# A change to a kernel

A Trainium2 kernel in Tile. Each change is traced through the code before it is run; then its result is given, and at the end why.

## The inputs

From the reference program:

~~~python
D_MODEL = 1024
BATCH = 1
SEQ = 256
DEPTH = 2
EPS = 1e-6
MLA_HEADS = 8
MLA_Q_LORA = 256
MLA_KV_LORA = 128
MLA_NOPE = 128
MLA_ROPE = 64
MLA_V = 128
MLA_QK = MLA_NOPE + MLA_ROPE
MLA_IN = MLA_Q_LORA + MLA_KV_LORA + MLA_ROPE
ROPE_THETA = 10000.0
Q_BLOCK = 128
MLSTM_HEADS = 8
MLSTM_V = D_MODEL // MLSTM_HEADS
MLSTM_QK = MLSTM_V // 2
MLSTM_QK_TOT = MLSTM_HEADS * MLSTM_QK
MLSTM_V_TOT = MLSTM_HEADS * MLSTM_V
MLSTM_IN = 2 * MLSTM_QK_TOT + MLSTM_V_TOT + D_MODEL + 2 * MLSTM_HEADS
MLSTM_CHUNK = 64
CONV_W = 4
GATE_CAP = 15.0
D_FF = 7 * D_MODEL // 2
N_EXPERTS = 8
TOP_K = 2
N_EVEN = (DEPTH + 1) // 2
N_ODD = DEPTH // 2
kernel_name = 'hybrid_mla_mlstm_moe_trunk'
~~~

The reference program's inputs, by name, type and shape:

~~~text
x: float32 [1, 256, 1024]
positions: int32 [1, 256]
norm_mix: float32 [2, 1024]
norm_ffn: float32 [2, 1024]
final_norm: float32 [1024]
mla_w_in: float32 [1, 1024, 448]
mla_q_norm: float32 [1, 256]
mla_w_qb: float32 [1, 256, 1536]
mla_kv_norm: float32 [1, 128]
mla_w_kvb: float32 [1, 128, 2048]
mla_w_out: float32 [1, 1024, 1024]
mlstm_w_in: float32 [1, 1024, 3088]
mlstm_conv_w: float32 [1, 4, 1024]
mlstm_conv_b: float32 [1, 1024]
mlstm_gate_b: float32 [1, 16]
mlstm_head_norm: float32 [1, 1024]
mlstm_w_out: float32 [1, 1024, 1024]
ffn_w_gate: float32 [1, 1024, 3584]
ffn_w_up: float32 [1, 1024, 3584]
ffn_w_down: float32 [1, 3584, 1024]
moe_router: float32 [1, 1024, 8]
moe_w_gate: float32 [1, 8, 1024, 3584]
moe_w_up: float32 [1, 8, 1024, 3584]
moe_w_down: float32 [1, 8, 3584, 1024]
~~~

## The kernel

This version passes the check below. Parts that the changes do not touch are left out, as marked.

~~~python
from contextlib import ExitStack
from functools import partial
import numpy as np
import concourse.bass as bass
import concourse.tile as tile
from concourse import mybir
from concourse.masks import make_identity
from concourse._compat import with_exitstack
F32 = mybir.dt.float32
F32R = mybir.dt.float32r
BF16 = mybir.dt.bfloat16
I32 = mybir.dt.int32
AF = mybir.ActivationFunctionType
OP = mybir.AluOpType
AX = mybir.AxisListType
P = 128
S = 256
NT = S // P
D = 1024
KB = D // P
EPS = 1e-6
HEADS = 8
Q_LORA, KV_LORA, NOPE, ROPE, VD = 256, 128, 128, 64, 128
QK = NOPE + ROPE
MLA_IN = Q_LORA + KV_LORA + ROPE
DFF = 3584
NCH = DFF // 512
NE = 8
MASKED = -1e30
SHIFT = 1000.0
TWO_PI = 6.283185307179586
NB_RAW = 10
NB_HI = 4
NB_LO = 4
AHEAD = 3
PUT_OFF = "put off"
# ... lines 37 to 43 stand in the diff
        m, e = np.frexp(rest)
        piece = float(np.ldexp(np.floor(m * 2**bits), e - bits))
        parts.append(piece)
        rest -= piece
    parts.append(float(np.float32(rest)))
    return parts
@with_exitstack
def trunk(ctx: ExitStack, tc: tile.TileContext, out, rope_inv, x, positions, norm_mix, norm_ffn,
          final_norm, mla_w_in, mla_q_norm, mla_w_qb, mla_kv_norm, mla_w_kvb, mla_w_out, mlstm_w_in,
          mlstm_w_gates, mlstm_conv_w, mlstm_conv_b, mlstm_gate_b, mlstm_head_norm, mlstm_w_out, ffn_w_gate,
          ffn_w_up, ffn_w_down, moe_w_gate, moe_w_up, moe_w_down, router_rows):
    nc = tc.nc
    one = ctx.enter_context(tc.tile_pool(name="one", bufs=1))
    weights = ctx.enter_context(tc.tile_pool(name="weights", bufs=1))
    big = ctx.enter_context(tc.tile_pool(name="big", bufs=1))
    work = ctx.enter_context(tc.tile_pool(name="work", bufs=2))
    psum = ctx.enter_context(tc.tile_pool(name="psum", bufs=1, space=bass.MemoryType.PSUM))
    count = [0]
    def uniq(name):
        count[0] += 1
        return f"{name}_{count[0]}"
    def const(shape, dtype, name):
        return one.tile(shape, dtype, name=name, tag=name)
    def bigt(shape, dtype, name):
        return big.tile(shape, dtype, name=uniq(name), tag="big", bufs=6)
    SINGLE = {"junk", "oh", "slots", "act0", "act1", "hid0", "hid1"}
    SHARED = {"lat": "hid", "qr": "act", "rope_u": "ye_hi", "rope_v": "ye_lo", "pr": "act", "pT": "hid", "conv": "hid",
# ... lines 71 to 77 stand in the diff
        if tag in turn:
            tag += str(turn[tag])
            turn[tag[:-1]] ^= both[0]
        return work.tile(shape, dtype, name=uniq(name), tag=tag, bufs=2 if tag not in SINGLE else 1)
    def ps(tag, shape, dtype=F32):
        return psum.tile(shape, dtype, name=uniq("ps_" + tag), tag=tag, bufs=4)
    def load(src, shape, key=None):
        if key in early:
            return early.pop(key)
        n = int(np.prod(shape[1:]))
        t = weights.tile([P, 2048], F32, name=uniq("raw"), tag="raw", bufs=NB_RAW)
        v = t[:, :n]
        if len(shape) == 3:
            v = v.rearrange("p (k c) -> p k c", k=shape[1])
        nc.sync.dma_start(v, src)
        return v
    early = {}
    put_off = []
    held = []
    chores = []
    begun = [False]
    def load_early(src, key):
        early[key] = bigt([P] + list(src.shape[1:]), F32, "early")
        nc.gpsimd.dma_start(early[key], src)
    def load_parts(e, c, i, tiles):
        early[e, c, i] = tiles
        for n, t in enumerate(tiles):
            nc.sync.dma_start(t, moe_w_down[e, 2 * c + i, :, n // 2, n % 2 * 512:(n % 2 + 1) * 512])
    class Stream:
        def __init__(self):
            self.items, self.ready, self.later, self.at = [], [], [], 0
        def piece(self, src, shape, use, after=None, key=None):
# ... lines 110 to 116 stand in the diff
                return split(v[:, 2 * j:2 * j + 2] if shape[1] == 4 else v[:, j], sub)
            self.items.append((partial(get, 0), lambda w: use(0, w), None))
            self.items.append((partial(get, 1), lambda w: use(1, w), after))
        def fill(self, upto, sub=nc.vector):
            while len(self.ready) < upto and self.at + len(self.ready) < len(self.items):
                self.ready.append(self.items[self.at + len(self.ready)][0](sub))
        def soon(self, n, f):
            self.later.append([n, f])
        def run(self):
            while self.at < len(self.items):
                last = len(self.items) - LAST
                self.fill(min(AHEAD + 1, last - self.at + 1) if self.at < last else AHEAD + 1)
                _, use, after = self.items[self.at]
                use(self.ready.pop(0))
                self.at += 1
# ... lines 132 to 138 left out
    def split(v, sub=nc.vector):
        vs = v if isinstance(v, list) else [v]
        shape = [P, 2, 512] if isinstance(v, list) else list(v.shape)
        n = int(np.prod(shape[1:]))
        hi = weights.tile([P, 1024], F32R, name=uniq("whi"), tag="whi", bufs=NB_HI)[:, :n]
        lo = weights.tile([P, 1024], F32R, name=uniq("wlo"), tag="wlo", bufs=NB_LO)[:, :n]
        if len(shape) == 3:
            hi = hi.rearrange("p (k c) -> p k c", k=shape[1])
            lo = lo.rearrange("p (k c) -> p k c", k=shape[1])
        if chores and begun[0]:
            chores.pop(0)()
        with ExitStack() as order:
            if held:
                for ins in held.pop(0):
                    order.enter_context(tc.issue_after(ins))
            for i, part in enumerate(vs):
                h, l = (hi[:, i], lo[:, i]) if isinstance(v, list) else (hi, lo)
                nc.scalar.copy(h, part)
                if sub == PUT_OFF:
                    put_off.append(partial(nc.vector.tensor_sub, l, part, h.bitcast(F32)))
                elif sub:
                    sub.tensor_sub(l, part, h.bitcast(F32))
        return hi, lo
    def mm3(o, l, r, start, stop):
        nc.tensor.matmul(o, l[0], r[0], start=start, stop=False)
        nc.tensor.matmul(o, l[0], r[1], start=False, stop=False)
        nc.tensor.matmul(o, l[1], r[0], start=False, stop=stop)
    def mm3s(terms):
        for o, l, r, start, _ in terms:
            nc.tensor.matmul(o, l[0], r[0], start=start, stop=False)
# ... lines 169 to 174 stand in the diff
    xv = x.rearrange("o (b p) d -> p (o b) d", p=P)
    nc.sync.dma_start(xs[:, 0], xv[:, 0])
    nc.sync.dma_start(xs[:, 1], xv[:, 1])
    PACKS = [("pack0", [(norm_mix[0:1].rearrange("l (b p) -> (l b) p", p=P), 8)]),
             ("pack1", [(mla_q_norm.rearrange("l (b p) -> (l b) p", p=P), 2), (mla_kv_norm, 1)]),
             ("pack2", [(norm_ffn.rearrange("l (b p) -> (l b) p", p=P), 16),
                        (norm_mix[1:2].rearrange("l (b p) -> (l b) p", p=P), 8),
                        (mlstm_conv_w.rearrange("o w (b p) -> (o w b) p", p=P), 32),
                        (mlstm_conv_b.rearrange("o (b p) -> (o b) p", p=P), 8),
                        (mlstm_head_norm.rearrange("o (b p) -> (o b) p", p=P), 8)])]
# ... lines 185 to 187 left out
    def load_pack(i, queue):
        name, parts = PACKS[i]
        n = sum(rows for _, rows in parts)
        pack = tmp([n, P], F32, name)
        at_row = 0
        for src, rows in parts:
            queue.dma_start(pack[at_row:at_row + rows], src)
            at_row += rows
        packs.append((pack, n))
    load_pack(0, nc.scalar)
    pos_i = tmp([NT, P], I32, "pos_i")
    nc.gpsimd.dma_start(pos_i, positions.rearrange("o (b p) -> (o b) p", p=P))
    inv = const([P, ROPE // 2], F32, "inv")
    nc.scalar.dma_start(inv, rope_inv.to_broadcast([P, ROPE // 2]))
    raw_in = [load(mla_w_in[i], [P, 4, MLA_IN]) for i in range(2)]
    load_pack(1, nc.sync)
    raw_qb = [load(mla_w_qb[0, k * P:(k + 1) * P], [P, HEADS * QK]) for k in range(2)]
    raw_kvb = load(mla_w_kvb[0], [P, HEADS * (NOPE + VD)])
    load_pack(2, nc.sync)
    gate_b = const([P, 2 * HEADS], F32, "gate_b")
    nc.gpsimd.dma_start(gate_b, mlstm_gate_b.to_broadcast([P, 2 * HEADS]))
    onesb = const([P, P], BF16, "onesb")
    nc.vector.memset(onesb, 1.0)
    def keep_warm(n):
        p = ps("b", [P, 512])
        for _ in range(n):
            nc.tensor.matmul(p, onesb, onesb[:, None, :].to_broadcast([P, 4, P]), start=True, stop=True)
    keep_warm(5)
    identb = const([P, P], BF16, "identb")
    nc.gpsimd.tensor_copy(identb, ident)
    tables = const([P, 512], F32, "tables")
    maskq = tables[:, 0:192].bitcast(BF16).rearrange("p (a c) -> p a c", a=3)
    masks = tables[:, 192:384].bitcast(BF16).rearrange("p (a c) -> p a c", a=3)
    for m, sign in ((maskq, 1), (masks, -1)):
        nc.gpsimd.memset(m, 0.0)
        for b in (0, 2):
            nc.gpsimd.affine_select(out=m[:, b], in_=m[:, b], compare_op=OP.is_ge, fill=MASKED, base=0,
                                    pattern=[[-sign, P]], channel_multiplier=sign)
    upto = tables[:, 384:512]
    nc.gpsimd.memset(upto, 1.0)
    nc.gpsimd.affine_select(out=upto, in_=upto, compare_op=OP.is_ge, fill=0.0, base=0,
                            pattern=[[1, P]], channel_multiplier=-1)
    ones = const([P, P], F32, "ones")
    nc.gpsimd.memset(ones, 1.0)
    beforeb = const([P, P], BF16, "beforeb")
    nc.gpsimd.memset(beforeb, 1.0)
    nc.gpsimd.affine_select(out=beforeb, in_=beforeb, compare_op=OP.is_gt, fill=0.0, base=0,
                            pattern=[[1, P]], channel_multiplier=-1)
    earlier = const([P, NE, NE], F32, "earlier")
    nc.gpsimd.memset(earlier, 1.0)
    nc.gpsimd.affine_select(out=earlier, in_=earlier, compare_op=OP.is_gt, fill=0.0, base=0,
                            pattern=[[1, NE], [-1, NE]], channel_multiplier=0)
    R = 32 + HEADS
    gg = const([P, NT, R], F32, "gg")
# ... lines 242 to 247 stand in the diff
    def to_columns(i, c0):
        pack, n = packs[i]
        p = ps("b", [P, n])
        nc.tensor.transpose(p, pack, ident[:n, :n])
        nc.vector.tensor_copy(col[:, c0:c0 + n], p)
    def gain(i):
        return col[:, i:i + 1]
    def rsqrt_steps(ssq, scales, name):
        n = ssq.shape[1]
        v = tmp([P, n], F32, name + "_v")
        y = tmp([P, n], F32, name + "_y")
        t = tmp([P, n], F32, name + "_t")
        yi = y.bitcast(I32)
        steps = [partial(nc.vector.tensor_scalar, v[:, a:b], ssq[:, a:b], 1.0 / width, EPS, op0=OP.mult, op1=OP.add)
                 for a, b, width in scales]
        steps += [partial(nc.vector.tensor_scalar, yi, v.bitcast(I32), 1, None, op0=OP.logical_shift_right),
                  partial(nc.vector.tensor_scalar, yi, yi, -1.0, float(0x5F3759DF), op0=OP.mult, op1=OP.add)]
        each = [slice(i, i + 1) for i in range(n)]
        if n <= NT:
            steps.append(partial(nc.vector.tensor_scalar, v, v, -0.5, None, op0=OP.mult))
        for _ in range(3):
            if n <= NT:
                steps += [partial(nc.vector.scalar_tensor_tensor, t[:, c], y[:, c], v[:, c], y[:, c],
                                  op0=OP.mult, op1=OP.mult) for c in each]
                steps += [partial(nc.vector.scalar_tensor_tensor, y[:, c], t[:, c], 1.5, y[:, c],
                                  op0=OP.add, op1=OP.mult) for c in each]
            else:
                steps += [partial(nc.vector.scalar_tensor_tensor, t, y, -0.5, y, op0=OP.mult, op1=OP.mult),
                          partial(nc.vector.tensor_mul, t, t, v),
                          partial(nc.vector.scalar_tensor_tensor, y, t, 1.5, y, op0=OP.add, op1=OP.mult)]
        return y, steps
    def rsqrt_pool(ssq, width, name):
        v, y, t = (tmp(list(ssq.shape), F32, name + part) for part in ("_v", "_y", "_t"))
        yi = y.bitcast(I32)
        nc.vector.tensor_scalar(v, ssq, 1.0 / width, EPS, op0=OP.mult, op1=OP.add)
        nc.vector.tensor_scalar(yi, v.bitcast(I32), 1, None, op0=OP.logical_shift_right)
        nc.vector.tensor_scalar(yi, yi, -1.0, float(0x5F3759DF), op0=OP.mult, op1=OP.add)
        nc.gpsimd.tensor_scalar(v, v, -0.5, None, op0=OP.mult)
        for _ in range(3):
            nc.gpsimd.tensor_mul(t, y, v)
            nc.gpsimd.tensor_mul(t, t, y)
            nc.gpsimd.tensor_scalar(t, t, 1.5, None, op0=OP.add)
            nc.gpsimd.tensor_mul(y, y, t)
        return y
    def rsqrt(ssq, scales, name):
        y, steps = rsqrt_steps(ssq, scales, name)
# ... lines 294 to 296 left out
    def square_sum(src, acc):
        junk = tmp([P, 1024], BF16, "junk")[:, :int(np.prod(src.shape[1:]))]
        nc.scalar.activation(junk, src, AF.Square, accum_out=acc)
    class Turned:
        def __init__(self, gain0):
            self.gain0, self.p = gain0, {}
        def turn(self, b, h):
            for k in range(4 * h, 4 * h + 4):
                if b == 0 and k % 2 == 0:
                    self.p[k // 2] = ps("a", [P, 2, S])
                nc.tensor.transpose(self.p[k // 2][:, k % 2, b * P:(b + 1) * P], xs[:, b, k * P:(k + 1) * P], ident)
        def parts(self, h):
            if h == 0:
                self.pair = bigt([P, KB, S], F32R, "xT_hi"), bigt([P, KB, S], F32R, "xT_lo")
            for k in (4 * h, 4 * h + 2, 4 * h + 1, 4 * h + 3):
                last = gain_split(self.pair[0][:, k:k + 1], self.pair[1][:, k:k + 1], self.p[k // 2][:, k % 2:k % 2 + 1],
                           self.gain0 + k)
            held[:] = [[(), last], [(), held[-1] if held else (), last, last]][h]
        def done(self, b, h):
            if h == 1:
                for bb in range(NT):
                    self.turn(bb, b)
                self.parts(b)
# ... lines 320 to 323 left out
        def rsqrt(self, name):
            return rsqrt(self.ssq, [(0, NT, D)], name)
    def gain_split(hi, lo, t, i):
        n = t.shape[1]
        for j in range(n):
            first = nc.scalar.activation(hi[:, j], t[:, j], AF.Copy, scale=gain(i + j))
            second = nc.vector.scalar_tensor_tensor(lo[:, j], t[:, j], gain(i + j), hi[:, j].bitcast(F32),
                                                    op0=OP.mult, op1=OP.subtract)
        return first.ins, second.ins
    def tok(pair, k, b):
        return pair[0][:, k, b * P:(b + 1) * P], pair[1][:, k, b * P:(b + 1) * P]
    def at(pair, *idx):
        return pair[0][idx], pair[1][idx]
    def add_to_x(p, b, h):
        nc.vector.tensor_add(xs[:, b, h * 512:(h + 1) * 512], p, xs[:, b, h * 512:(h + 1) * 512])
    def in_order():
        return tc.manual_schedule(engines={nc.tensor.engine, nc.vector.engine, nc.scalar.engine})
    class Out:
        def __init__(self, w, done=None):
            self.w, self.done = w, done
            self.acc = {(b, h): ps("b", [P, 512]) for b in range(NT) for h in range(2)}
        def weights(self, i):
            raw = load(self.w[i], [P, 2, D])
            return [split(raw[:, kk]) for kk in range(2)]
        def rows(self, i, pair, wps=None, between={}):
# ... lines 349 to 392 left out
    sin = const([P, NT, ROPE // 2], F32, "sin")
    cos = const([P, NT, ROPE // 2], F32, "cos")
# ... lines 395 to 397 left out
    for part in _parts_of_two_pi():
# ... lines 399 to 401 left out
    rx, more = rsqrt_steps(ssq, [(0, NT, D)], "mix0")
    steps += more
    def step(n=1):
        for _ in range(min(n, len(steps))):
# ... lines 406 to 438 left out
    nc.scalar.activation(cos, turns, AF.Sin, scale=-1.0, bias=half_pi)
# ... lines 440 to 468 left out
    r, more = rsqrt_steps(ssq, [(0, NT, Q_LORA), (NT, 2 * NT, KV_LORA)], "lat")
# ... lines 470 to 472 left out
    scale = QK ** -0.5
# ... lines 474 to 544 left out
    def heads_out(h2):
# ... lines 546 to 555 left out
        hi = tmp([P, 2, S], F32R, "hT_hi")
        lo = tmp([P, 2, S], F32R, "hT_lo")
# ... lines 558 to 560 left out
    for half in range(2):
# ... lines 562 to 585 left out
        for b in range(NT):
            p = ps("a", [P, 4, VD])
            mm3(p, tok(cT, 2, b), at(wkv4, slice(None), slice(None), slice(NOPE, NOPE + VD)), True, True)
            nc.scalar.activation(vt[:, b, half * 512:(half + 1) * 512].rearrange("p (h c) -> p h c", h=4), p, AF.Copy,
                                 scale=r[:, 2 + b:3 + b])
# ... lines 591 to 622 left out
    def dot(acc, a, b):
        junk = tmp([P, 1024], BF16, "junk")
# ... lines 625 to 630 left out
    x_wr = const([P, NT, NE], F32, "x_wr")
    piece = []
# ... lines 633 to 641 left out
    class Chunk:
        def __init__(self, aT, r, nb, wg, wu, wd, c, down, before):
# ... lines 644 to 646 left out
            for which, w in enumerate((wg, wu)):
                p = [ps("a", [P, 512]) for _ in range(nb)]
                for i in range(2):
                    raw = load(w[c, i], [P, 4, 512])
# ... lines 651 to 656 left out
                for b in range(nb):
# ... lines 658 to 661 left out
                    else:
                        hid = tmp([P, 512], F32, "hid")
# ... lines 664 to 667 left out
        def transposed(self, tags=("hT_hi", "hT_lo")):
            self.parts = parts = []
            for b in range(self.nb):
# ... lines 671 to 673 left out
                hi = tmp([P, 4, P], F32R, tags[0])
                lo = tmp([P, 4, P], F32R, tags[1])
# ... lines 676 to 678 left out
        def finish(self, i):
            raw = load(self.wd[2 * self.c + i], [P, 2, D])
# ... lines 681 to 690 left out
        for kk, h, b in order:
# ... lines 692 to 721 left out
    def by_channel(piece):
        p2 = [ps("a", [P, 2, S]) for _ in range(2)]
        for i in range(2):
            raw = load(mlstm_w_in[piece, i], [P, 4, 512])
# ... lines 726 to 733 left out
    def convolved(c, p):
        src = tmp([P, S], F32, "qks")
        nc.vector.tensor_mul(src, p, rb)
        cv = tmp([P, S], F32, "conv")
        nc.scalar.activation(cv, src, AF.Identity, scale=gain(COL_CW + 3 * 8 + c), bias=gain(COL_CB + c))
# ... lines 739 to 749 left out
    G = 2 * HEADS
# ... lines 751 to 757 left out
    gl = const([P, NT, G], F32, "gl")
# ... lines 759 to 765 left out
    nc.scalar.activation(gl, gl, AF.Tanh, scale=1.0 / 15.0)
    nc.vector.tensor_scalar(gl, gl, 15.0, None, op0=OP.mult)
    lf = const([P, NT, HEADS], F32, "lf")
    nc.scalar.activation(lf, gl[:, :, HEADS:], AF.Exp, scale=-1.0)
    nc.scalar.activation(lf, lf, AF.Ln, bias=1.0)
# ... lines 771 to 774 left out
    nF = const([P, NT, HEADS], F32, "nF")
# ... lines 776 to 783 left out
    Mr = tmp([R, S], F32, "Mr")
    nc.vector.tensor_tensor_scan(Mr, gr, gr, 0.0, op0=OP.max, op1=OP.max)
    nM = tmp([R, 3, P], F32R, "nM")
    for blocks, src in ((slice(0, 2), Mr), (slice(2, 3), Mr[:, P:])):
        n = src.shape[1] // P
        src = src.rearrange("p (a c) -> p a c", a=n)
# ... lines 790 to 795 left out
    floor = const([P, NT, HEADS], F32, "floor")
# ... lines 797 to 800 left out
    def by_token(c0):
        pv = [ps("a", [P, 512]) for _ in range(NT)]
        for i in range(2):
            raw = load(mlstm_w_in[c0 // 512, i], [P, 4, 512])
# ... lines 805 to 828 left out
    for h in range(HEADS):
# ... lines 830 to 838 left out
        part = slice((h % 2) * 64, (h % 2) * 64 + 64)
        qh, kh = qk[part, h // 2], qk[part, 4 + h // 2]
        nc.tensor.matmul(s[:, 0:2], kh[:, :P], qh, start=True, stop=True)
        nc.tensor.matmul(s[:, 2], kh[:, P:], qh[:, P:], start=True, stop=True)
        nc.vector.scalar_tensor_tensor(wts[h // 4][:, h % 4], s, 0.125, ex, op0=OP.mult, op1=OP.mult)
# ... lines 844 to 846 left out
    for h in range(HEADS):
# ... lines 848 to 853 left out
        nc.vector.scalar_tensor_tensor(dh, n[:, :, VD], -1.0, floor[:, :, h], op0=OP.mult, op1=OP.max)
# ... lines 855 to 857 left out
        hm.append(wt[:, 0:2])
# ... lines 859 to 864 left out
    og = bigt([P, NT, D], F32, "og")
    for h in range(2):
        pv = by_token(2048 + h * 512)
        for b in range(NT):
            nc.scalar.activation(og[:, b, h * 512:(h + 1) * 512], pv[b], AF.Sigmoid, scale=rx[:, b:b + 1])
    for e, c, i in EARLY[:3]:
        load_early(moe_w_down[e, 2 * c + i], (e, c, i))
    x_gain = bigt([P, NT, D], F32, "x_gain")
    ssq_h = const([P, 2, NT], F32, "ssq_h")
    lg = const([P, NT, NE], F32, "lg")
    gt = tmp([P, NT, NE, NE], F32, "gt")
    eq = tmp([P, NT, NE, NE], F32, "eq")
    rank = const([P, NT, NE], F32, "rank")
    sel = const([P, NT, NE], BF16, "sel")
    slot = const([P, NT, NE], F32, "slot")
    slots = tmp([P, S], F32, "slots")
    nc.gpsimd.iota(slots, pattern=[[1, S]], base=-int(SHIFT), channel_multiplier=0,
                   allow_small_or_imprecise_dtypes=True)
    gains = []
    for h in range(2):
        gains.append(tmp([P, 512], F32, ("ye_hi", "ye_lo")[h]))
        nc.gpsimd.dma_start(gains[h], norm_ffn[1:2, h * 512:(h + 1) * 512].to_broadcast([P, 512]))
    def times_gain(b, h):
        part = slice(h * 512, (h + 1) * 512)
        nc.vector.tensor_mul(x_gain[:, b, part], xs[:, b, part], gains[h])
    def square(b, h):
        square_sum(xs[:, b, h * 512:(h + 1) * 512], ssq_h[:, h, b:b + 1])
    def compare():
        full = [P, NE, NE]
        for b in range(NT):
            other = lg[:, b][:, None, :].to_broadcast(full)
            mine = lg[:, b][:, :, None].to_broadcast(full)
            nc.vector.tensor_tensor(gt[:, b], other, mine, op=OP.is_gt)
            nc.vector.tensor_tensor(eq[:, b], other, mine, op=OP.is_equal)
            nc.vector.tensor_mul(eq[:, b], eq[:, b], earlier)
        nc.vector.tensor_add(gt, gt, eq)
        nc.vector.tensor_reduce(rank, gt, axis=AX.X, op=OP.add)
        nc.vector.tensor_scalar(sel, rank, 2.0, None, op0=OP.is_lt)
    l_rows = ps("a", [2 * NE, S])
    def logit_rows(i, pair):
        for j in range(2):
            k = 2 * i + j
            for n in range(2):
                nc.tensor.matmul(l_rows, wo_pair[:, k].rearrange("p a e -> p (a e)"), pair[n][:, j],
                                 start=k + n == 0, stop=k == KB - 1 and n == 1)
        if i < HEADS // 2 - 1:
            return
        l_sb.append(tmp([2 * NE, S], F32, "ohT"))
        nc.scalar.copy(l_sb[0], l_rows)
    l_sb, l_p, pp = [], [], []
    def logits():
        l_p.append(ps("a", [P, NT, 2, NE]))
        for b in range(NT):
            nc.tensor.transpose(l_p[0][:, b].rearrange("p a c -> p (a c)"), l_sb[0][:, b * P:(b + 1) * P],
                                ident[:2 * NE, :2 * NE])
        nc.vector.tensor_add(lg, x_wr, l_p[0][:, :, 0])
        nc.vector.tensor_add(lg, lg, l_p[0][:, :, 1])
        compare()
    def places():
        pp.append(ps("a", [P, 3, NE]))
        p = pp[0]
        nc.tensor.matmul(p[:, 0], beforeb, sel[:, 0], start=True, stop=True)
        nc.tensor.matmul(p[:, 1], onesb, sel[:, 0], start=True, stop=False)
        nc.tensor.matmul(p[:, 1], beforeb, sel[:, 1], start=False, stop=True)
        nc.tensor.matmul(p[:, 2], onesb, sel[:, 0], start=True, stop=False)
        nc.tensor.matmul(p[:, 2], onesb, sel[:, 1], start=False, stop=True)
        nc.vector.scalar_tensor_tensor(slot, sel, -SHIFT, p[:, 0:2], op0=OP.mult, op1=OP.add)
        ohs.append(one_hot(0, 0))
        two_best()
    ohs = []
    is1 = const([P, NT, NE], F32, "is1")
    is2 = const([P, NT, NE], F32, "is2")
    top = const([P, 2, NT], F32, "top")
# ... lines 938 to 943 stand in the diff
        nc.vector.tensor_scalar(is1, rank, 0.0, None, op0=OP.is_equal)
# ... lines 945 to 958 stand in the diff
        square(b, h)
    out_mlstm = Out(mlstm_w_out, to_experts)
    while chores:
        chores.pop(0)()
    ys = []
    for h2 in range(HEADS // 2):
        t = ps("a", [P, 2, S])
        y = tmp([P, 2, NT, VD], F32, "y")
        for j in range(2):
            h = 2 * h2 + j
            for b in range(NT):
                nc.vector.scalar_tensor_tensor(y[:, j, b], hm[h][:, b], r[:, 2 * h + b:2 * h + b + 1],
                                               og[:, b, h * VD:(h + 1) * VD], op0=OP.mult, op1=OP.mult)
                nc.tensor.transpose(t[:, j, b * P:(b + 1) * P], y[:, j, b], ident)
        late = h2 == HEADS // 2 - 1
        hi = tmp([P, 2, S], F32R, "ye_hi" if late else "hT_hi")
        lo = tmp([P, 2, S], F32R, "ye_lo" if late else "hT_lo")
        gain_split(hi, lo, t, COL_HN + 2 * h2)
        ys.append((hi, lo))
        if h2:
            logit_rows(h2 - 1, ys[h2 - 1])
        if h2 == 1:
            out_mlstm.rows(0, ys[0])
    tokens, act, hid, hT, acc, frow = {}, {}, {}, {}, {}, []
    def expert_chunk(e, c):
# ... lines 984 to 1006 stand in the diff
            frow.append(bigt([P, D], F32, "frow"))
# ... lines 1008 to 1014 stand in the diff
                nc.tensor.transpose(t[:, j], h[:, j * P:(j + 1) * P], ident)
            hi = tmp([P, 4, P], F32R, "hT_hi")
            lo = tmp([P, 4, P], F32R, "hT_lo")
# ... lines 1018 to 1033 stand in the diff
        ye = []
        for h in range(2):
            hi = tmp([P, 512], F32R, "ye_hi")
            nc.scalar.copy(hi, acc[h])
            ye.append([hi])
        for h in range(2):
            lo = tmp([P, 512], F32R, "ye_lo")
            nc.vector.tensor_sub(lo, acc[h], ye[h][0].bitcast(F32))
            ye[h].append(lo)
        for h in range(2):
            for b in range(NT):
                moe.soon(1 + h, partial(scatter, e, h, b, ye[h]))
    def last_down(e, c):
        tiles, ye = [], []
        def get(h, kk, sub):
# ... lines 1049 to 1058 stand in the diff
            if h == 0:
                lo = tmp([P, 512], F32R, "ye_lo")
                nc.vector.tensor_sub(lo, acc[h], hi.bitcast(F32))
                ye.append((hi, lo))
            else:
                scattered(0, ye[0])
                scattered(1, (hi,))
        def scattered(h, ye):
            for b in range(NT):
                scatter(e, h, b, ye)
                to_final_norm(b, h)
        for h in range(2):
            for kk in range(2):
                moe.items.append((partial(get, h, kk), partial(use, h, kk), partial(half_summed, h) if kk else None))
    halves = [slice(0, 512), slice(512, 1024)]
    fin = []
    def to_final_norm(b, h):
        if not fin:
            fin.append(bigt([P, NT, D], F32, "fin"))
            fin.append([tmp([P, 2], F32, "fin_s") for _ in range(NT)])
        nc.scalar.activation(tmp([P, 512], BF16, "oh"), xs[:, b, halves[h]], AF.Square, accum_out=fin[1][b][:, h:h + 1])
        if h == 0:
            nc.gpsimd.tensor_mul(fin[0][:, b, halves[h]], xs[:, b, halves[h]], frow[0][:, halves[h]])
    def final_norm_out():
        ov = out.rearrange("o (b p) d -> p (o b) d", p=P)
        for b in range(NT):
            ssq, xg = fin[1][b], fin[0]
            both = tmp([P, 1], F32, "fin_b")
            nc.vector.tensor_add(both, ssq[:, 0:1], ssq[:, 1:2])
            r = rsqrt(both, [(0, 1, D)], "fin")
            nc.scalar.activation(xg[:, b, halves[0]], xg[:, b, halves[0]], AF.Copy, scale=r)
            nc.vector.scalar_tensor_tensor(xg[:, b, halves[1]], xs[:, b, halves[1]], r, frow[0][:, halves[1]],
                                           op0=OP.mult, op1=OP.mult)
            for part in halves:
                nc.sync.dma_start(ov[:, b, part], xg[:, b, part])
    def scatter(e, h, b, ye):
        ohT = tokens[e][1]
        p = ps("b", [P, 512])
        for n, part in enumerate(ye):
# ... lines 1098 to 1104 stand in the diff
            expert_chunk(e, c)
            if e + c:
                expert_down(*((e, c - 1) if c else (e - 1, NCH - 1)))
    expert_down(NE - 1, NCH - 1)
    last_down(NE - 1, NCH - 1)
    for e, c, i in EARLY[3:]:
        load_early(moe_w_down[e, 2 * c + i], (e, c, i))
    first = out_mlstm.weights(HEADS // 2 - 3)
    region = ExitStack()
    region.enter_context(in_order())
    nearly = out_mlstm.weights(HEADS // 2 - 2)
    out_mlstm.rows(HEADS // 2 - 3, ys[-3], first, {4: partial(logit_rows, HEADS // 2 - 1, ys[-1]), 6: logits})
    last = out_mlstm.weights(HEADS // 2 - 1)
    out_mlstm.rows(HEADS // 2 - 2, ys[-2], nearly, {2: places})
    moe.fill(1)
    out_mlstm.rows(HEADS // 2 - 1, ys[-1], last, {4: partial(moe.fill, 2, PUT_OFF)})
    load_parts(0, NCH - 2, 1, [tmp([P, 512], F32, tag) for tag in ("ye_hi", "ye_lo", "ye_hi", "ye_lo")])
    moe.fill(3, PUT_OFF)
    def their_weights():
        nc.gpsimd.tensor_mul(top[:, 1], top[:, 1], norm[0])
        nc.scalar.activation(top[:, 0], top[:, 1], AF.Sigmoid, scale=-1.0)
        nc.scalar.activation(top[:, 1], top[:, 1], AF.Sigmoid)
        nc.scalar.activation(warm, top[:, 1], AF.Silu)
    def combine_weights():
        for b in range(NT):
# ... lines 1130 to 1135 stand in the diff
        for b in range(NT):
            nc.tensor.transpose(t[:, b * P:(b + 1) * P], oh[:, b], ident)
        nc.scalar.copy(ohT, t)
        return ohT
    def scales(oh):
        p = ps("a", [P, 1])
        for b in range(NT):
            nc.tensor.matmul(p, oh[:, b], norm[0][:, b:b + 1], start=b == 0, stop=b == NT - 1)
        scale = tmp([P, 1], F32, "scale")
# ... lines 1145 to 1160 stand in the diff
    tokens[0] = [pair, None, None]
    ssq = tmp([P, NT], F32, "moe_s")
    nc.vector.tensor_add(ssq, ssq_h[:, 0], ssq_h[:, 1])
# ... lines 1164 to 1181 stand in the diff
    rv = nc.values_load(over[0:1, 0:1], min_val=0, max_val=1)
    xg = bigt([P, KB, P], F32, "xg")
    with tc.If(rv > 0):
        for e in range(NE):
            oh = one_hot(e, P)
            ohT, scale = by_slot(oh, F32), scales(oh)
            for k4 in range(2):
                nc.vector.tensor_copy(xg[:, 4 * k4:4 * k4 + 4], gathered(oh, k4))
            acc = [ps("b", [P, 512]) for _ in range(2)]
            for c in range(NCH):
                gu = []
                for w in (moe_w_gate[e], moe_w_up[e]):
                    p = ps("a", [P, 512])
                    for i in range(2):
                        raw = load(w[c, i], [P, 4, 512])
                        for kk in range(4):
                            nc.tensor.matmul(p, xg[:, 4 * i + kk], raw[:, kk], start=i + kk == 0, stop=i + kk == 4)
                    gu.append(p)
                a = tmp([P, 512], F32, "act")
                nc.scalar.activation(a, gu[0], AF.Silu, scale=scale)
                hid = tmp([P, 512], F32, "hid")
                nc.vector.scalar_tensor_tensor(hid, gu[1], scale, a, op0=OP.mult, op1=OP.mult)
                t = ps("a", [P, 4, P])
                for j in range(4):
                    nc.tensor.transpose(t[:, j], hid[:, j * P:(j + 1) * P], ident)
                hT = tmp([P, 4, P], F32, "hT_hi")
                nc.vector.tensor_copy(hT, t)
                for i in range(2):
                    raw = load(moe_w_down[e, 2 * c + i], [P, 2, D])
                    for h in range(2):
                        for kk in range(2):
                            j = 2 * i + kk
                            nc.tensor.matmul(acc[h], hT[:, j], raw[:, kk, h * 512:(h + 1) * 512],
                                             start=c == 0 and j == 0, stop=c == NCH - 1 and j == 3)
            for h in range(2):
                ye = tmp([P, 512], F32, "ye_hi")
                nc.scalar.copy(ye, acc[h])
                for b in range(NT):
                    p = ps("a", [P, 512])
                    nc.tensor.matmul(p, ohT[:, b * P:(b + 1) * P], ye, start=True, stop=True)
                    xo = xs[:, b, h * 512:(h + 1) * 512]
                    nc.vector.scalar_tensor_tensor(xo, p, cw[:, b, e:e + 1], xo, op0=OP.mult, op1=OP.add)
# ... lines 1224 to 1229 left out
def _by_rows(w, n):
    w = np.asarray(w)
    return w.reshape(w.shape[:-2] + (-1, n, P, w.shape[-1])).swapaxes(-3, -2)
def _by_chunks(w):
    w = np.asarray(w)
    w = w.reshape(w.shape[:-2] + (2, 4, P, -1, 512))
    lead = w.ndim - 5
    return w.transpose(tuple(range(lead)) + tuple(lead + a for a in (3, 0, 2, 1, 4)))
def _laid_out(inputs):
    gates = np.asarray(inputs["mlstm_w_in"])[0, :, 3072:]
    out = {name: inputs[name] for name in _AS_THEY_ARE}
    out.update(mla_w_in=_by_rows(inputs["mla_w_in"][0], 4), mla_w_out=_by_rows(inputs["mla_w_out"][0], 2),
               mlstm_w_in=_by_chunks(np.asarray(inputs["mlstm_w_in"])[0, :, :3072]),
               mlstm_w_gates=gates.reshape(KB, P, 2 * HEADS).swapaxes(0, 1), mlstm_w_out=_by_rows(inputs["mlstm_w_out"][0], 2),
               ffn_w_gate=_by_chunks(inputs["ffn_w_gate"][0]), ffn_w_up=_by_chunks(inputs["ffn_w_up"][0]),
               ffn_w_down=_by_rows(inputs["ffn_w_down"][0], 2), moe_w_gate=_by_chunks(inputs["moe_w_gate"][0]),
               moe_w_up=_by_chunks(inputs["moe_w_up"][0]), moe_w_down=_by_rows(inputs["moe_w_down"][0], 2))
    return {name: np.ascontiguousarray(a) for name, a in out.items()}
def kernel(**inputs):
# ... lines 1249 to 1254 left out
    args = {"rope_inv": nc.dram_tensor("rope_inv_dram", inv.shape, F32, kind="ExternalInput").ap()}
    for name, a in _laid_out(inputs).items():
        arrays[f"{name}_dram"] = a
        args[name] = nc.dram_tensor(f"{name}_dram", a.shape, mybir.dt.from_np(a.dtype), kind="ExternalInput").ap()
    rows = np.ascontiguousarray(np.swapaxes(inputs["moe_router"][0], 0, 1))
    arrays["router_rows_dram"] = rows
    args["router_rows"] = nc.dram_tensor("router_rows_dram", rows.shape, F32, kind="ExternalInput").ap()
    args["out"] = nc.dram_tensor("out_dram", (1, S, D), F32, kind="ExternalOutput").ap()
# ... lines 1263 to 1266 left out
~~~

## The check

Each version is built for the chip and then run in the instruction-level simulator with its race detector on. The run must end, and the outputs must be finite and agree with the reference within bounds. A version can fail by a data race, a semaphore race, a deadlock, NaN or inf, wrong values, a read of memory that it has not written, or a refusal by the build. The simulator fills memory that was never written with NaN and refuses most reads of bytes that still belong to an earlier tile. Tile gives a tile its slot at its first write; tiles of one tag take their slots in the order in which the code first writes them, while other ready work may be reordered; a deadlock over slots is found when the kernel is built. The race detector takes semaphore waits and drains, with what follows from them, as order. Queue order serves between TensorE's matmuls and transposes, except in the row-tile case below; on another engine it does not order a compute instruction's write after an earlier compute instruction's read, whatever the distance. It also counts as data races, when nothing orders them, two engines on one PSUM bank and 32-partition quadrant, reads included; two matmuls from different row tiles of one tiling mode into one bank and quadrant; and two Pool instructions in which different Q7 cores both read or both write the same 16 partitions, the cores being counted from each operand's start partition. A wait on an engine's compute instruction covers its earlier compute instructions. Most reads of SBUF or PSUM bytes last written under another tensor's name are refused, padding included.

## Change 1, to the kernel above

~~~diff
--- before.py
+++ after.py
@@ -37,7 +37,12 @@
 LAST = 10
 T_LAG = 2
 T_LAST = 1
-EARLY = (4, 0, 0), (4, 0, 1), (0, 1, 1), (6, 0, 0)
+EARLY = (0, 2, 0), (0, 2, 1), (0, 3, 0), (0, 3, 1)
+WIDE = (True, False, True, False, True, False, True, False)
+N = 64
+def _ranks():
+    wide, narrow = [iter(r) for r in (range(sum(WIDE)), range(sum(WIDE), len(WIDE)))]
+    return [next(wide if w else narrow) for w in WIDE]
 def _parts_of_two_pi():
     parts, rest = [], TWO_PI
     for bits in (8, 8, 8):
@@ -71,7 +76,7 @@
               "qks": "act", "y": "hid", "pack0": "hT_hi", "pack1": "hT_lo", "pack2": "ye_hi", "pos_i": "oh",
               "pos_f": "slots", "ang": "ohT", "turns": "ohT", "gt": "oh", "eq": "ohT", "raw_g": "ohT", "rg": "ohT",
               "kr": "ohT", "cx": "oh", "rows": "hT_hi", "rb": "slots", "g_rows": "oh", "nM": "ye_hi", "gr": "ohT",
-              "Mr": "ohT"}
+              "Mr": "ohT", "oh_r": "junk"}
     turn, both = {"act": 0, "hid": 0}, [1]
     def tmp(shape, dtype, name):
         tag = SHARED.get(name, name)
@@ -110,7 +115,7 @@
             raw = []
             def get(j, sub):
                 if not raw:
-                    raw.append(load(src, shape, key))
+                    raw.append(load(None if key in early else src(), shape, key))
                 v = raw[0]
                 if isinstance(v, list):
                     return [w.rearrange("p a c -> p (a c)") for w in split(v[2 * j:2 * j + 2], sub)]
@@ -169,6 +174,11 @@
             nc.tensor.matmul(o, l[1], r[0], start=False, stop=False)
         for o, l, r, _, stop in terms:
             nc.tensor.matmul(o, l[0], r[1], start=False, stop=stop)
+    def mm2s(terms):
+        for o, l, r, start, _ in terms:
+            nc.tensor.matmul(o, l, r[0], start=start, stop=False)
+        for o, l, r, _, stop in terms:
+            nc.tensor.matmul(o, l, r[1], start=False, stop=stop)
     ident = const([P, P], F32, "ident")
     make_identity(nc, ident)
     xs = const([P, NT, D], F32, "xs")
@@ -242,6 +252,9 @@
     nc.gpsimd.memset(gg, 0.0)
     pick = const([R, HEADS], F32R, "pick")
     nc.gpsimd.tensor_add(pick, ident[:R, :HEADS], ident[:R, 32:32 + HEADS])
+    by_place = const([P, NE], F32, "by_place")
+    for n, rank_there in enumerate(_ranks()):
+        nc.gpsimd.memset(by_place[:, n:n + 1], float(rank_there))
     half_pi = const([P, 1], F32, "half_pi")
     nc.gpsimd.memset(half_pi, TWO_PI / 4)
     col = const([P, NCOL], F32, "col")
@@ -938,6 +951,14 @@
     tt = const([P, NT, NE], F32, "tt")
     cw = const([P, NT, NE], F32, "cw")
     most = const([P, 1], F32, "most")
+    cnt = one.tile([P, NT, NE], F32, name="cnt", tag="lf")
+    few = one.tile([P, 4, NE], F32, name="few", tag="gl")
+    place = one.tile([P, NE, NE], F32, name="place", tag="cos")
+    slot_at = one.tile([P, NT, NE], F32, name="slot_at", tag="nF")
+    cw_at = one.tile([P, NT, NE], F32, name="cw_at", tag="floor")
+    ids = one.tile([P, NE], I32, name="ids", tag="x_wr")
+    twice = one.tile([P, N], F32, name="twice", tag="sin")
+    nc.gpsimd.tensor_add(twice, ident[:, :N], ident[:, N:])
     over = const([1, 1], I32, "over")
     warm = const([P, NT], F32, "warm")
     def two_best():
@@ -945,14 +966,59 @@
         nc.vector.tensor_scalar(is2, rank, 1.0, None, op0=OP.is_equal)
         nc.vector.tensor_reduce(top[:, 0], lg, axis=AX.X, op=OP.max)
         nc.vector.tensor_mul(tt, lg, is2)
-        nc.vector.tensor_reduce(most, pp[0][:, 2], axis=AX.X, op=OP.max)
+        nc.vector.tensor_copy(cnt[:, 0], pp[0][:, 2])
+        nc.vector.tensor_copy(cnt[:, 1], pp[0][:, 2])
         nc.vector.tensor_reduce(top[:, 1], tt, axis=AX.X, op=OP.add)
-        nc.vector.tensor_scalar(over, most[0:1], float(P), None, op0=OP.is_gt)
         nc.vector.tensor_sub(top[:, 1], top[:, 1], top[:, 0])
     def one_hot(e, base):
         oh = tmp([P, NT, P], F32, "oh")
         for b in range(NT):
             nc.vector.tensor_scalar(oh[:, b], slots[:, base:base + P], slot[:, b, e:e + 1], None, op0=OP.is_equal)
+        return oh
+    def expert_places():
+        nc.vector.memset(cnt[:, 1, 0:1], SHIFT)
+        full = [P, NE, NE]
+        other, mine = cnt[:, 1][:, None, :].to_broadcast(full), cnt[:, 1][:, :, None].to_broadcast(full)
+        more = tmp([P, 2, NE, NE], F32, "Mr")
+        nc.vector.tensor_tensor(more[:, 0], other, mine, op=OP.is_gt)
+        nc.vector.tensor_tensor(more[:, 1], other, mine, op=OP.is_equal)
+        nc.vector.tensor_mul(more[:, 1], more[:, 1], earlier)
+        nc.vector.tensor_add(more[:, 0], more[:, 0], more[:, 1])
+        nc.vector.tensor_reduce(few[:, 0], more[:, 0], axis=AX.X, op=OP.add)
+        nc.vector.tensor_tensor(place, by_place[:, :, None].to_broadcast(full), few[:, 0][:, None, :].to_broadcast(full),
+                                op=OP.is_equal)
+        nc.vector.tensor_scalar(few[:, 1], slots[:, :NE], SHIFT, None, op0=OP.add)
+        nc.vector.tensor_mul(more[:, 0], place, few[:, 1][:, None, :].to_broadcast(full))
+        nc.vector.tensor_reduce(few[:, 2], more[:, 0], axis=AX.X, op=OP.add)
+        nc.vector.tensor_copy(ids, few[:, 2])
+    def at_places(dst, src):
+        full = [P, NT, NE, NE]
+        each = tmp(full, F32, "Mr")
+        nc.vector.tensor_tensor(each, place[:, None].to_broadcast(full), src[:, :, None].to_broadcast(full), op=OP.mult)
+        nc.vector.tensor_reduce(dst, each, axis=AX.X, op=OP.add)
+    def slots_at_places():
+        at_places(slot_at, slot)
+        nc.vector.tensor_scalar(few[:, 3], few[:, 0], sum(WIDE) - 0.5, float(P - N), op0=OP.is_ge, op1=OP.mult)
+        nc.vector.tensor_add(slot, slot, few[:, 3][:, None, :].to_broadcast([P, NT, NE]))
+        nc.vector.tensor_add(cnt[:, 0], cnt[:, 0], few[:, 3])
+        nc.vector.tensor_reduce(most, cnt[:, 0], axis=AX.X, op=OP.max)
+        nc.vector.tensor_scalar(over, most[0:1], float(P), None, op0=OP.is_gt)
+    def expert_at(n):
+        if n == 0:
+            return 0
+        if not numbers:
+            numbers.extend(nc.values_load_multi_w_load_instructions(
+                ids[0:1, :], engines=[nc.sync.engine], min_val=0, max_val=NE - 1,
+                skip_runtime_bounds_check_because="a sum of expert numbers of which one alone is taken")[1])
+        return numbers[n]
+    numbers = []
+    def one_hot_at(n):
+        oh = tmp([P, NT, P], F32, "oh")
+        m = P if WIDE[n] else N
+        for b in range(NT):
+            nc.vector.tensor_scalar(oh[:, b].rearrange("p (a c) -> p a c", c=m),
+                                    slots[:, None, :m].to_broadcast([P, P // m, m]), slot_at[:, b, n:n + 1], None,
+                                    op0=OP.is_equal)
         return oh
     def to_experts(b, h):
         times_gain(b, h)
@@ -984,23 +1050,37 @@
         for w, after in ((moe_w_gate, gated), (moe_w_up, upped)):
             p = []
             for i in range(2):
-                moe.piece(w[e, c, i], [P, 4, 512], partial(inner, e, i, p),
+                moe.piece(lambda w=w, i=i: w[expert_at(e), c, i], [P, 4, 512], partial(inner, e, i, p),
                           partial(after, e, c, p) if i else None)
     def inner(e, i, p, j, w):
         if i + j == 0:
             p.append(ps("a", [P, 512]))
         xg = tokens[e][0]
         k = 4 * i + 2 * j
+        if not WIDE[e]:
+            mm2s([(p[0], xg[:, k + kk], at(w, slice(None), kk), k + kk == 0, k + kk == KB - 1) for kk in range(2)])
+            return
         mm3s([(p[0], (xg[:, 0, k + kk], xg[:, 1, k + kk]), at(w, slice(None), kk), k + kk == 0, k + kk == KB - 1)
               for kk in range(2)])
     def gated(e, c, p):
         act[e, c] = tmp([P, 512], F32, "act")
-        nc.scalar.activation(act[e, c], p[0], AF.Silu, scale=tokens[e][2])
+        if WIDE[e]:
+            nc.scalar.activation(act[e, c], p[0], AF.Silu, scale=tokens[e][2])
+        else:
+            nc.scalar.copy(act[e, c], p[0])
         if c == 3 and e + 1 < NE:
-            oh = one_hot(e + 1, 0)
-            pair = bigt([P, 2, KB, P], F32R, "xg")
+            oh = one_hot_at(e + 1)
+            if WIDE[e + 1]:
+                pair = bigt([P, 2, KB, P], F32R, "xg")
+                parts, moving = (pair[:, 0], pair[:, 1]), oh
+            else:
+                pair = bigt([P, KB, P], F32R, "xg")
+                parts = pair[:, :, :N], pair[:, :, N:]
+                moving = tmp([P, NT, N], F32, "oh_r")
+                for b in range(NT):
+                    nc.vector.tensor_scalar(moving[:, b], oh[:, b, :N], norm[0][:, b:b + 1], None, op0=OP.mult)
             for k4 in range(2):
-                moe.soon(2 + 2 * k4, partial(gather, oh, pair, k4))
+                moe.soon(2 + 2 * k4, partial(gather, moving, parts, k4))
             tokens[e + 1] = [pair, None, None]
             moe.soon(6, partial(of_slots, e + 1, oh))
         elif c == 3:
@@ -1008,7 +1088,23 @@
             nc.gpsimd.dma_start(frow[0], final_norm[None, :].to_broadcast([P, D]))
     def upped(e, c, p):
         h = tmp([P, 512], F32, "hid")
-        nc.vector.scalar_tensor_tensor(h, p[0], tokens[e][2], act.pop((e, c)), op0=OP.mult, op1=OP.mult)
+        a = act.pop((e, c))
+        if WIDE[e]:
+            nc.vector.scalar_tensor_tensor(h, p[0], tokens[e][2], a, op0=OP.mult, op1=OP.mult)
+        else:
+            nc.scalar.copy(h, p[0])
+        def both_parts():
+            t = ps("a", [P, 2, 4, N])
+            for n, src in enumerate((a, h)):
+                for j in range(4):
+                    nc.tensor.matmul(t[:, n, j], src[:, j * P:(j + 1) * P], twice, start=n + j == 0, stop=n + j == 4)
+            pair = tmp([P, 4, P], F32R, "hT_hi")
+            hid = tmp([P, 2, 4, N], F32, "hT_lo")
+            nc.scalar.activation(hid[:, 0], t[:, 0], AF.Silu)
+            nc.vector.tensor_mul(hid[:, 1], t[:, 1], hid[:, 0])
+            nc.scalar.copy(pair[:, :, :N], hid[:, 1])
+            nc.vector.tensor_sub(pair[:, :, N:], hid[:, 1], pair[:, :, :N].bitcast(F32))
+            hT[e, c] = pair
         def transposed():
             t = ps("a", [P, 4, P])
             for j in range(4):
@@ -1018,16 +1114,20 @@
             nc.scalar.copy(hi, t)
             nc.vector.tensor_sub(lo, t, hi.bitcast(F32))
             hT[e, c] = hi, lo
-        moe.soon(T_LAST if (e, c) == (NE - 1, NCH - 1) else T_LAG, transposed)
+        moe.soon(T_LAST if (e, c) == (NE - 1, NCH - 1) else T_LAG, transposed if WIDE[e] else both_parts)
     def expert_down(e, c):
         for i in range(1 if (e, c) == (NE - 1, NCH - 1) else 2):
-            moe.piece(moe_w_down[e, 2 * c + i], [P, 2, D], partial(outer, e, c, i),
+            moe.piece(lambda i=i: moe_w_down[expert_at(e), 2 * c + i], [P, 2, D], partial(outer, e, c, i),
                       partial(summed, e) if i and c == NCH - 1 else None, (e, c, i))
     def outer(e, c, i, j, w):
         k = 2 * i + j
         for h in range(2):
             if c + k == 0:
                 acc[h] = ps("b", [P, 512])
+        if not WIDE[e]:
+            mm2s([(acc[h], hT[e, c][:, k], at(w, slice(None), slice(h * 512, h * 512 + 512)),
+                   c + k == 0, c == NCH - 1 and k == 3) for h in range(2)])
+            return
         mm3s([(acc[h], at(hT[e, c], slice(None), k), at(w, slice(None), slice(h * 512, h * 512 + 512)),
                c + k == 0, c == NCH - 1 and k == 3) for h in range(2)])
     def summed(e):
@@ -1049,10 +1149,13 @@
             if not tiles:
                 tiles.extend([tables] + [tmp([P, 512], F32, tag) for tag in ("act1", "hid1", "junk")])
                 for n, t in enumerate(tiles):
-                    nc.sync.dma_start(t, moe_w_down[e, 2 * c + 1, :, n % 2, n // 2 * 512:(n // 2 + 1) * 512])
+                    nc.sync.dma_start(t, moe_w_down[expert_at(e), 2 * c + 1, :, n % 2, n // 2 * 512:(n // 2 + 1) * 512])
             return split(tiles[2 * h + kk], sub)
         def use(h, kk, w):
-            mm3(acc[h], at(hT[e, c], slice(None), 2 + kk), w, False, kk == 1)
+            if WIDE[e]:
+                mm3(acc[h], at(hT[e, c], slice(None), 2 + kk), w, False, kk == 1)
+            else:
+                mm2s([(acc[h], hT[e, c][:, 2 + kk], w, False, kk == 1)])
         def half_summed(h):
             hi = tmp([P, 512], F32R if h == 0 else F32, "ye_hi")
             nc.scalar.copy(hi, acc[h])
@@ -1098,7 +1201,7 @@
             nc.tensor.matmul(p, ohT[:, b * P:(b + 1) * P] if part.dtype == F32R else ohT[:, b * P:(b + 1) * P].bitcast(F32),
                              part, start=n == 0, stop=n == len(ye) - 1)
         xo = xs[:, b, h * 512:(h + 1) * 512]
-        nc.vector.scalar_tensor_tensor(xo, p, cw[:, b, e:e + 1], xo, op0=OP.mult, op1=OP.add)
+        nc.vector.scalar_tensor_tensor(xo, p, cw_at[:, b, e:e + 1], xo, op0=OP.mult, op1=OP.add)
     moe = Stream()
     for e in range(NE):
         for c in range(NCH):
@@ -1130,6 +1233,7 @@
             nc.vector.tensor_scalar(cw[:, b], is1[:, b], top[:, 0, b:b + 1], None, op0=OP.mult)
         for b in range(NT):
             nc.vector.scalar_tensor_tensor(cw[:, b], is2[:, b], top[:, 1, b:b + 1], cw[:, b], op0=OP.mult, op1=OP.add)
+        at_places(cw_at, cw)
     def by_slot(oh, dtype):
         ohT = tmp([P, S], dtype, "ohT")
         t = ps("a", [P, S])
@@ -1145,16 +1249,16 @@
         nc.scalar.copy(scale, p)
         return scale
     def gathered(oh, k4):
-        t = ps("a", [P, 4, P])
+        t = ps("a", [P, 4, oh.shape[2]])
         for b in range(NT):
             for j in range(4):
                 k = 4 * k4 + j
                 nc.tensor.matmul(t[:, j], x_gain[:, b, k * P:(k + 1) * P], oh[:, b],
                                  start=b + j == 0, stop=b == NT - 1 and j == 3)
         return t
-    def gather(oh, pair, k4):
+    def gather(oh, parts, k4):
         t = gathered(oh, k4)
-        hi, lo = pair[:, 0, 4 * k4:4 * k4 + 4], pair[:, 1, 4 * k4:4 * k4 + 4]
+        hi, lo = [part[:, 4 * k4:4 * k4 + 4] for part in parts]
         nc.scalar.copy(hi, t)
         nc.vector.tensor_sub(lo, t, hi.bitcast(F32))
     pair = bigt([P, 2, KB, P], F32R, "xg")
@@ -1164,18 +1268,21 @@
     norm = [rsqrt_pool(ssq, D, "moe")]
     both[0] = 0
     turn.update(act=1, hid=1)
-    load_parts(2, 0, 0, [tables] + [tmp([P, 512], F32, tag) for tag in ("act", "hid", "junk")])
+    load_parts(0, 1, 1, [tables] + [tmp([P, 512], F32, tag) for tag in ("act", "hid", "junk")])
     turn.update(act=0, hid=0)
-    gather(ohs[0], pair, 0)
+    first_parts = pair[:, 0], pair[:, 1]
+    gather(ohs[0], first_parts, 0)
     while put_off:
         put_off.pop(0)()
-    gather(ohs[0], pair, 1)
+    gather(ohs[0], first_parts, 1)
     moe.fill(4)
     their_weights()
     def of_slots(e, oh):
-        tokens[e][1:] = by_slot(oh, F32R), scales(oh)
+        tokens[e][1:] = by_slot(oh, F32R), scales(oh) if WIDE[e] else None
     moe.soon(3, partial(of_slots, 0, ohs[0]))
+    moe.soon(4, expert_places)
     moe.soon(5, combine_weights)
+    moe.soon(9, slots_at_places)
     moe.run()
     region.close()
     final_norm_out()
~~~

### Trace

1. Hunks in order.
 - `EARLY` becomes (0,2,0),(0,2,1),(0,3,0),(0,3,1); `WIDE`, `N` = 64 and `_ranks` are new.
 - `oh_r` shares tag `junk`; `piece` takes a callable for `src`; `mm2s` is new.
 - `by_place` [128,8]; seven `one` tiles reuse the tags lf, gl, cos, nF, floor, x_wr, sin.
 - `two_best`, `expert_places`, `at_places`, `slots_at_places`, `expert_at`, `one_hot_at`: counts, ranking, register loads.
 - `expert_chunk`/`inner`/`gated`/`upped`/`both_parts`: the narrow path; `xg` is [P,KB,P] for narrow experts.
 - `expert_down`/`outer`/`last_down`/`scatter`: run-time expert, `cw_at`.
 - `gather` takes `parts`; `load_parts(0, 1, 1, ...)`; extra `soon` calls.

2. Shared tags in `one`: do the new tiles fit? `twice` has 64 floats, as `sin` (2×32). `place` has 64, as `cos`. `few` has 32, as `gl`. `cnt`, `slot_at` and `cw_at` have 16, as `lf`, `nF` and `floor`. `ids` has 8 against 16 in `x_wr`. The last printed read of `x_wr` is in `logits`, and `ids` is written in `expert_places`, traced later. No order problem appears in the printed lines.

3. Ranking. `_ranks()` gives [0,4,1,5,2,6,3,7]. `cnt[:, 1, 0:1]` = 1000 forces expert 0 to rank 0, so place 0 is expert 0, matching `if n == 0: return 0`. `earlier` breaks ties, so ranks are distinct. `few[:, 1]` = slots + 1000 = 0..7, so `ids` holds expert numbers. The values agree.

4. Overflow. A narrow expert has rank 4 or more, so expert 0 aside, three other experts have at least its count: 4c ≤ 512 and c ≤ 128. Adding `P - N` = 64 moves place 64 to 128, where `one_hot(e, P)` begins, and `slot_at` is taken before the addition. This closes.

5. Narrow arithmetic. `xg` columns 0–63 hold hi and 64–127 lo. `mm2s` gives 128 output rows, and `twice` adds row p to row p+64. In `both_parts`, `t` is [P,2,4,64] = 512 fp32, one bank; start holds only at n = j = 0 and stop only at n = 1, j = 3. The Trainium skill (PSUM page) says a matmul without `first_mm` overwrites where the bit is clear, so the later columns are right. `one_hot_at` doubles the columns, so the scatter adds hi and lo rows. `norm` is folded into `moving`, on VectorE, in legal memories.

6. `junk`, `act1`, `hid1` and `tables` now hold (0,1,1). Does `oh_r` at `gated(0,3)` wait on them? The item order is C(0,0); C(0,1), D(0,0); C(0,2), D(0,1); C(0,3), D(0,2). D(0,1) is used and split before C(0,3), so `junk` is free by then.

7. Tag `big`, `bufs=6`: who holds slots when expert 1's `xg` is first written? `x_gain` is read by every gather, so it is live: 1. The four `EARLY` tiles come from `load_early`, which uses `bigt`: 4. Expert 0's `xg` is read by chunks 0 to 6: 1. The sum is 6, with nothing spare. Expert 1's `xg` is the seventh.
 In the old version six were live at the start too, but (0,1,1) was one of them and D(0,1) ends before C(0,3), so one slot was free by then. The new list has no member read that early: (0,2,*) belongs to D(0,2), after C(0,3), and (0,3,*) later still.

8. Does read-ahead release (0,2,0) in time? Number C(0,3)'s items 0..7: gate 0–3, up 4–7. Then D(0,2) i=0 gives items 8 (`get` 0) and 9 (`get` 1), i=1 gives 10 and 11. `run` calls `self.fill(min(AHEAD + 1, ...))` before each use, so at item k the splits of k..k+3 have been traced. `gated` is item 3's `after`; it calls `moe.soon(2 + 2 * k4, partial(gather, moving, parts, k4))`.
 The countdown is in the left-out lines 132 to 138. If it counts items, a count of 2 set there falls due after item 4 or item 5, depending on whether it is lowered in the same trip. After item 4 splits reach item 7; after item 5 they reach item 8. Item 9, the second half of (0,2,0), is traced only at the top of trip 6. Only a countdown one item longer than its number would let it through.

9. What waits on what. The first write of expert 1's `xg` is `nc.scalar.copy(hi, t)` in `gather` for k4 = 0. It needs a slot, hence the release of (0,2,0), which needs both halves read. The second half is read by `nc.scalar.copy(h, part)` and the `tensor_sub` of item 9's `split`. Both sit later in the code, on ScalarE and VectorE, inside `region.enter_context(in_order())`, which names tensor, vector and scalar in `manual_schedule`. ScalarE's item 9 copy cannot pass the `hi` copy ahead of it, and the `hi` copy cannot start without that read. It is a cycle over slots.

10. Can another of the six leave first? Expert 0's `xg` is read by chunks 4 to 6, later. `x_gain` is read by the later gathers too. (0,2,1), (0,3,0) and (0,3,1) are split later than item 9. Neither `frow` nor `fin` is allocated yet, and the fallback `xg` comes after `region.close()`. None leaves.

11. Remaining places. `expert_at` issues its register load at the first fill for expert 1, long after `expert_places` at `soon(4)`. `one_hot_at(1)` at C(0,3) comes long after `slots_at_places` at `soon(9)`. `over` is written there before `values_load`. No earlier fault is met.

12. Weighing. Arithmetic, tags in `one` and PSUM use hold up. The seventh `big` tile has no slot until a read that stands behind its own first write in fixed order. This holds on every schedule and would be found while the kernel is built; the remaining doubt is the unprinted countdown. The forecast is a deadlock over the `big` slots.

Verdict before the run: it deadlocks (chance of passing: 15 in 100).

### Result

The version deadlocked.

~~~text
DeadlockException: Deadlock detected!
Tile xg_1002_4727 (needed by I-4761, InstTensorCopy from kernel.py::1262) is waiting for a slot of tag 'big' of pool 'big' (bufs=6); all of that tag's slots are held by early_799_3849, early_800_3851, early_801_3853, early_834_4000, x_gain_802_3855, xg_870_4182.
Tile raw_1092_5101 (needed by I-5102, InstDMACopy from kernel.py::97) is waiting for a slot of tag 'raw' of pool 'weights' (bufs=10); all of that tag's slots are held by raw_1018_4806, raw_1028_4842, raw_1034_4865, raw_1039_4887, raw_1055_4954, raw_1063_4985, raw_1069_5008, raw_1074_5030, raw_1081_5055, raw_1086_5077.
If the tiles on a line above must be live at the same time, raise bufs= for their tag or give some of them another tag.
  line 1370, in kernel: with tile.TileContext(nc) as tc:
~~~

## Trying a fix

Steps 7 to 10 found it: the six holders of `big` are `x_gain_802`, `xg_870` and the four `early` tiles, with `xg_1002` seventh; the full `raw` tag likely follows. One `EARLY` member must be read before C(0,3), and D(0,1)'s (0,1,0) is.

~~~diff
--- before.py
+++ after.py
@@ -38,5 +38,5 @@
 T_LAG = 2
 T_LAST = 1
-EARLY = (0, 2, 0), (0, 2, 1), (0, 3, 0), (0, 3, 1)
+EARLY = (0, 1, 0), (0, 2, 0), (0, 2, 1), (0, 3, 0)
 WIDE = (True, False, True, False, True, False, True, False)
 N = 64
~~~

The splits of (0,1,0) precede C(0,3), so `x_gain`, expert 0's `xg` and three early tiles leave the sixth slot to expert 1's `xg`. The number of early tiles stays four; (0,3,1) goes through `raw`, while (0,1,0) leaves it. No space is added. The remaining risk is a fault behind the deadlock, in the narrow path or the run-time expert loads, neither of which has run yet. Chance of passing: 77 in 100.

The patched version passed the check.

The pass confirms that one `big` slot is now free for expert 1's `xg` and that nothing the deadlock hid fails the check; the patched version was not run on a chip. The patch cures the slot cycle. It gives up the early load of (0,3,1), which now goes through `raw`. The cause's "One `EARLY` member must be read before C(0,3)" is too strong: dropping one member would also leave a slot.

## Why change 1 failed

The deciding rule is Tile's: a tile takes its slot at its first write, and a slot frees only after its holder's last access. Before the change (0,1,1) was in `EARLY`, and `expert_down(0, 1)` is queued ahead of `expert_chunk(0, 3)`, so one slot had been read out before the second `xg` was first written.

On a chip. The build stops while the instructions are being ordered, so no program exists and nothing reaches a chip.

The trace in hindsight. Steps 7 to 10 decided it, and they hold: the six holders counted there match the message one for one. Step 8 rested on the countdown in left-out lines; the result settles that it did not let item 9's split come before the gather. The wait of `raw` was not forecast. Steps 3, 5 and 6 concern values and `junk`; the patched version keeps the lines that they argue from and passes.

To carry over. When a change alters which tiles are prefetched into a tag whose slots are all in use, check that some holder's last access can finish without waiting, through a fixed engine order or through data, for the next tile's first write.
